# A change to a kernel

A Trainium2 kernel in Tile. Each change is traced through the code before it is run; then its result is given, and at the end why.

## The inputs

From the reference program:

~~~python
D_MODEL = 2048
BATCH = 1
SEQ = 256
DEPTH = 1
MIX_WIDTH = D_MODEL
CHUNK = 128
SGU_HEADS = 8
SGU_WIDTH = MIX_WIDTH // 2
SGU_HEAD_DIM = SGU_WIDTH // SGU_HEADS
RET_HEADS = 8
RET_WIDTH = MIX_WIDTH - SGU_WIDTH
RET_HEAD_DIM = RET_WIDTH // RET_HEADS
IN_WIDTH = 2 * SGU_WIDTH + 4 * RET_WIDTH
D_FF = ((8 * D_MODEL // 3 + 255) // 256) * 256
ROPE_BASE = 10000.0
EPS = 1e-6
kernel_name = "hybrid_sgu_retention_block"
_first_inputs = setup_inputs
_narrow_inputs = setup_inputs
_drawn_inputs = setup_inputs
def setup_inputs(seed: int = 0) -> dict:
    key = jax.random.key(seed)
    ks = jax.random.split(key, 18)
    f = jnp.float32
    n = lambda k, shape, s: jax.random.normal(k, shape, f) * s
    return {
        "x": jax.random.normal(ks[0], (BATCH, SEQ, D_MODEL), f),
        "norm1_g": 1.0 + n(ks[1], (DEPTH, D_MODEL), 0.02),
        "w_in": n(ks[2], (DEPTH, D_MODEL, IN_WIDTH), D_MODEL ** -0.5),
        "sgu_ln_g": 1.0 + n(ks[3], (DEPTH, SGU_HEADS, SGU_HEAD_DIM), 0.02),
        "sgu_ln_b": n(ks[4], (DEPTH, SGU_HEADS, SGU_HEAD_DIM), 0.02),
        "w_spatial": n(ks[5], (DEPTH, SGU_HEADS, CHUNK, CHUNK), CHUNK ** -0.5),
        "b_spatial": 1.0 + n(ks[6], (DEPTH, SGU_HEADS, CHUNK), 0.02),
        "ret_gn_g": 1.0 + n(ks[7], (DEPTH, RET_HEADS, RET_HEAD_DIM), 0.02),
        "ret_gn_b": n(ks[8], (DEPTH, RET_HEADS, RET_HEAD_DIM), 0.02),
        "w_out": n(ks[9], (DEPTH, MIX_WIDTH, D_MODEL), MIX_WIDTH ** -0.5),
        "norm2_g": 1.0 + n(ks[10], (DEPTH, D_MODEL), 0.02),
        "w_gate": n(ks[11], (DEPTH, D_MODEL, D_FF), D_MODEL ** -0.5),
        "w_up": n(ks[12], (DEPTH, D_MODEL, D_FF), D_MODEL ** -0.5),
        "w_down": n(ks[13], (DEPTH, D_FF, D_MODEL), D_FF ** -0.5),
        "final_norm_g": 1.0 + n(ks[14], (D_MODEL,), 0.02),
    }
def setup_inputs(seed=0):
    import zlib
    import numpy as np
    out = dict(_first_inputs(seed))
    spreads = {}
    factors = {'sgu_ln_g': 7.903,
     'sgu_ln_b': 7.821,
     'b_spatial': 5.05,
     'ret_gn_g': 8.0,
     'ret_gn_b': 8.0,
     'norm2_g': 5.061,
     'final_norm_g': 2.783}
    for name, (base, spread) in spreads.items():
        noise = np.random.default_rng([zlib.crc32(name.encode()), seed]).standard_normal(out[name].shape)
        drawn = base * np.exp(spread * noise) if base else spread * noise
        out[name] = __import__('jax').numpy.asarray(drawn.astype(out[name].dtype))
    for name, factor in factors.items():
        out[name] = (out[name] * factor).astype(out[name].dtype)
    return out
def setup_inputs(seed=0):
    out = dict(_narrow_inputs(seed))
    wider = {'sgu_ln_g': 4.13,
     'sgu_ln_b': 4.11,
     'b_spatial': 3.97,
     'ret_gn_g': 4.27,
     'ret_gn_b': 4.52,
     'final_norm_g': 3.13}
    for name, times in wider.items():
        mean = out[name].mean()
        out[name] = (mean + times * (out[name] - mean)).astype(out[name].dtype)
    return out
def setup_inputs(seed=0):
    import zlib
    import numpy as np
    out = dict(_drawn_inputs(seed))
    spreads = {}
    factors = {}
    for name, (base, spread) in spreads.items():
        noise = np.random.default_rng([zlib.crc32(name.encode()), seed]).standard_normal(out[name].shape)
        drawn = base * np.exp(spread * noise) if base else spread * noise
        out[name] = __import__('jax').numpy.asarray(drawn.astype(out[name].dtype))
    for name, factor in factors.items():
        out[name] = (out[name] * factor).astype(out[name].dtype)
    return out
~~~

## The kernel

This version passes the check below.

~~~python
import itertools
from contextlib import ExitStack
import concourse.bass as bass
import concourse.tile as tile
from concourse import mybir
from concourse._compat import with_exitstack
F32 = mybir.dt.float32
F32R = mybir.dt.float32r
I32 = mybir.dt.int32
AF = mybir.ActivationFunctionType
ALU = mybir.AluOpType
PSUM = bass.MemoryType.PSUM
P = 128
S = 256
NT = S // P
D = 2048
KD = D // P
H = 8
SGU = 1024
DFF = 5632
KF = DFF // P
NC = 512
HC = NC // P
HN = NC // 2
NF = DFF // NC
EPS = 1e-6
PAD_BIG = 480
PAD_BASE = 32
SEVEN_GU = (1, 3, 5)
SEVEN_DOWN = (2, 6, 10, 14, 17)
WARM = 10
@with_exitstack
def block_kernel(ctx: ExitStack, tc: tile.TileContext, a: dict, out: bass.AP):
    nc = tc.nc
    big = ctx.enter_context(tc.tile_pool(name="big", bufs=1))
    wp = ctx.enter_context(tc.tile_pool(name="wp", bufs=3))
    base = ctx.enter_context(tc.tile_pool(name="base", bufs=1))
    acc = ctx.enter_context(tc.tile_pool(name="acc", bufs=4, space=PSUM))
    sm = ctx.enter_context(tc.tile_pool(name="sm", bufs=4, space=PSUM))
    def mm(o, l, r, start, stop):
        nc.tensor.matmul(o, lhsT=l, rhs=r, start=start, stop=stop)
    def split(src, cols, step):
        parts = []
        for c in range(0, cols, step):
            hi = wp.tile([P, step], F32R, name="hi", bufs=4, padded_shape=[P, 1024])
            lo = wp.tile([P, step], F32R, name="lo", bufs=4, padded_shape=[P, 1024])
            nc.scalar.copy(hi, src[:, c:c + step])
            nc.vector.tensor_tensor(out=lo, in0=src[:, c:c + step], in1=hi.bitcast(F32), op=ALU.subtract)
            parts.append((hi, lo))
        return parts
    def load_piece(src, step=1024):
        raw = wp.tile([P, 2048], F32, name="raw", bufs=3)
        nc.sync.dma_start(raw, src)
        return split(raw, 2048, step)
    def rsqrt(v, shape, pool, name):
        t = pool.tile([P] + shape, I32, name=name + "t", bufs=2)
        g = pool.tile([P] + shape, I32, name=name + "g", bufs=2)
        nc.vector.tensor_single_scalar(t, v.bitcast(I32), 1, op=ALU.logical_shift_right)
        nc.vector.tensor_scalar(out=g, in0=t, scalar1=-1.0, scalar2=float(0x5F3759DF), op0=ALU.mult, op1=ALU.add)
        y = g.bitcast(F32)
        if shape == [1]:
            vh = pool.tile([P, 1], F32, name=name + "h", bufs=2)
            nc.vector.tensor_single_scalar(vh, v, -0.5, op=ALU.mult)
        for i in range(3):
            w = pool.tile([P] + shape, F32, name=name + "w", bufs=2)
            r = pool.tile([P] + shape, F32, name=name + "r", bufs=6)
            if shape == [1]:
                nc.vector.tensor_scalar(out=w, in0=y, scalar1=y, scalar2=vh, op0=ALU.mult, op1=ALU.mult)
                nc.vector.tensor_scalar(out=r, in0=w, scalar1=1.5, scalar2=y, op0=ALU.add, op1=ALU.mult)
            else:
                nc.vector.tensor_tensor(out=w, in0=y, in1=y, op=ALU.mult)
                nc.vector.scalar_tensor_tensor(out=w, in0=w, scalar=-0.5, in1=v, op0=ALU.mult, op1=ALU.mult)
                nc.vector.scalar_tensor_tensor(out=r, in0=w, scalar=1.5, in1=y, op0=ALU.add, op1=ALU.mult)
            y = r
        return y
    def row_rstd(parts, pool):
        n = parts.shape[1]
        v = pool.tile([P, 1], F32, name="rs_v", bufs=2)
        nc.vector.tensor_reduce(out=v, in_=parts[:, 0:n - 1], op=ALU.add, axis=mybir.AxisListType.X)
        nc.vector.tensor_scalar(out=v, in0=v, scalar1=1.0 / D, scalar2=EPS, op0=ALU.mult, op1=ALU.add)
        w = pool.tile([P, 1], F32, name="rs_u", bufs=2)
        nc.vector.tensor_scalar(
            out=w, in0=parts[:, n - 1:n], scalar1=1.0 / D, scalar2=v, op0=ALU.mult, op1=ALU.add)
        return rsqrt(w, [1], pool, "rs_")
    big.tile([P, PAD_BIG], F32, name="pad_big")
    base.tile([P, PAD_BASE], F32, name="pad_base")
    def row_rstd_end(parts, pool):
        n = parts.shape[1]
        v, w, vh, sd, y, u, r = (pool.tile([P, 1], F32, name=f"re_{i}", bufs=2) for i in range(7))
        nc.vector.tensor_reduce(out=v, in_=parts[:, 0:n - 1], op=ALU.add, axis=mybir.AxisListType.X)
        nc.vector.tensor_scalar(out=v, in0=v, scalar1=1.0 / D, scalar2=EPS, op0=ALU.mult, op1=ALU.add)
        nc.scalar.activation(sd, parts[:, n - 1:n], AF.Sqrt, scale=1.0 / D, bias=v)
        nc.vector.tensor_scalar(out=w, in0=parts[:, n - 1:n], scalar1=1.0 / D, scalar2=v, op0=ALU.mult, op1=ALU.add)
        nc.vector.tensor_single_scalar(vh, w, -0.5, op=ALU.mult)
        nc.vector.reciprocal(y, sd)
        nc.vector.tensor_scalar(out=u, in0=y, scalar1=y, scalar2=vh, op0=ALU.mult, op1=ALU.mult)
        nc.vector.tensor_scalar(out=r, in0=u, scalar1=1.5, scalar2=y, op0=ALU.add, op1=ALU.mult)
        return r
    x_sb = [big.tile([P, D], F32, name=f"x{n}") for n in range(NT)]
    hT = [big.tile([P, 4, 2 * S], F32R, name=f"hT{i}") for i in range(4)]
    mT = [big.tile([P, 4, 2 * S], F32R, name=f"mT{i}") for i in range(4)]
    head = base.tile([P, 2 * KD + 2 * S], F32, name="head")
    cols = head[:, 0:2 * KD]
    ident = base.tile([P, P], F32, name="ident")
    ones = base.tile([P, P], F32, name="ones")
    sq1 = base.tile([P, NT, 4], F32, name="sq1")
    sq2 = base.tile([P, NT, 4], F32, name="sq2")
    sq3 = base.tile([P, NT, 8], F32, name="sq3")
    def gemm_tok(lT, pieces, order, todo=(), apart=0):
        ps = [acc.tile([P, NC], F32, name="acc") for _ in range(NT)]
        todo = dict(todo)
        k_first, k_last = 4 * order[0], 4 * order[-1] + 3
        def row_tile(n, ks):
            for k, wh, wl in ks:
                ah = lT[k // 4][:, k % 4, n * P:(n + 1) * P]
                al = lT[k // 4][:, k % 4, S + n * P:S + (n + 1) * P]
                mm(ps[n], ah, wh, k == k_first, False)
                mm(ps[n], ah, wl, False, False)
                mm(ps[n], al, wh, False, k == k_last)
        kept = []
        for i, g in enumerate(order):
            for f in todo.get(i, ()):
                f()
            parts = pieces(g)
            per = 4 // len(parts)
            ks = [
                (4 * g + per * j + q, hi[:, q * NC:(q + 1) * NC], lo[:, q * NC:(q + 1) * NC])
                for j, (hi, lo) in enumerate(parts) for q in range(per)
            ]
            if i < len(order) - apart:
                for k in ks:
                    for n in range(NT):
                        row_tile(n, [k])
            else:
                kept += ks
        if kept:
            for n in range(NT):
                row_tile(n, kept)
        return ps
    p1 = ExitStack()
    mix = p1.enter_context(tc.tile_pool(name="mix", bufs=1))
    nc.vector.memset(ones, 1.0)
    for _ in range(WARM):
        ps = sm.tile([P, NC], F32, name="sm")
        mm(ps[:, 0:P], ones, ones, True, True)
    warm = mix.tile([P, 1], F32, name="warm")
    nc.scalar.activation(warm, ones[:, 0:1], AF.Silu)
    def work():
        return mix.tile([P, NC], F32, name="work", bufs=22)
    def const8():
        return mix.tile([P, H, P], F32, name="const8", bufs=2)
    first = []
    stage = [x_sb[0][:, 0:2 * NC], x_sb[0][:, 2 * NC:], x_sb[1][:, 0:2 * NC]]
    for g in range(4):
        raw = wp.tile([P, 2048], F32, name="raw", bufs=3)
        def load_w(c, n):
            nc.sync.dma_start(raw[:, c * NC:(c + n) * NC], a["w_in"][0, g][:, c * NC:(c + n) * NC])
        if g == 0:
            xt1 = work()
            xt = [head[:, 2 * KD:2 * KD + 2 * S], xt1]
            nc.sync.dma_start(head, a["head"])
            load_w(0, 1)
            load_w(1, 1)
            nc.sync.dma_start(xt1, a["xT1"])
            load_w(2, 2)
        else:
            xt = [stage[g - 1][:, j * NC:(j + 1) * NC] for j in range(2)]
            nc.sync.dma_start(stage[g - 1], a["xT"][g - 1])
            load_w(0, 2)
            load_w(2, 2)
        parts = []
        for q in range(4):
            src = xt[q // 2][:, q % 2 * S:(q % 2 + 1) * S]
            k = 4 * g + q
            nc.scalar.activation(hT[g][:, q, 0:S], src, AF.Copy, scale=cols[:, k:k + 1])
            nc.vector.scalar_tensor_tensor(
                out=hT[g][:, q, S:2 * S], in0=src, scalar=cols[:, k:k + 1],
                in1=hT[g][:, q, 0:S].bitcast(F32), op0=ALU.mult, op1=ALU.subtract)
            if g == 0:
                parts += split(raw[:, q * NC:(q + 1) * NC], NC, NC)
            elif q % 2:
                parts += split(raw[:, (q - 1) * NC:(q + 1) * NC], 2 * NC, NC if g == 1 else 2 * NC)
        first.append(parts)
    csn = mix.tile([P, NT, 2, 64], F32, name="csn")
    wsT, xi = const8(), const8()
    tril = mix.tile([P, P], F32, name="tril")
    vecs = mix.tile([P, 2 * H], F32, name="vecs")
    bs, zeta = vecs[:, 0:H], vecs[:, H:2 * H]
    gains = {}
    def load_x():
        for n in range(NT):
            nc.sync.dma_start(x_sb[n], a["x"][n * P:(n + 1) * P])
        nc.sync.dma_start(csn, a["csn"])
    def load_gains(i):
        gains[i] = mix.tile([P, 2, SGU], F32, name="gains")
        nc.sync.dma_start(gains[i], a["gains"][2 * i:2 * i + 2].partition_broadcast(P))
    def load_sgu():
        nc.sync.dma_start(wsT, a["wsT"])
        nc.sync.dma_start(tril, a["tril"])
        nc.sync.dma_start(vecs, a["vecs"])
    def mask_sgu():
        nc.vector.tensor_tensor(out=wsT, in0=wsT, in1=tril.unsqueeze(1).broadcast_to([P, H, P]), op=ALU.mult)
    def load_xi():
        nc.sync.dma_start(ident, a["ident"])
        nc.sync.dma_start(xi, a["xi"].partition_broadcast(P))
    def load_decay():
        st["decay"] = const8()
        nc.sync.dma_start(st["decay"], a["decay"])
    def sumsq(src, dst):
        junk = wp.tile([P, NC], mybir.dt.bfloat16, name="junk", bufs=1)
        nc.scalar.activation(junk[:, 0:src.shape[1]], src, AF.Square, accum_out=dst)
    rstd1, cosr, sinr, nsinr = [], [], [], []
    def stats1():
        for n in range(NT):
            for c in range(4):
                sumsq(x_sb[n][:, c * NC:(c + 1) * NC], sq1[:, n, c:c + 1])
            r = base.tile([P, 1], F32, name=f"rstd1_{n}")
            nc.vector.tensor_copy(r, row_rstd(sq1[:, n, :], base))
            rstd1.append(r)
            for lst, src, f in ((cosr, csn[:, n, 0, :], 1.0), (sinr, csn[:, n, 1, :], 1.0), (nsinr, csn[:, n, 1, :], -1.0)):
                t = mix.tile([P, 64], F32, name=f"rot{len(cosr)}{len(sinr)}{len(nsinr)}")
                nc.vector.tensor_scalar(out=t, in0=src, scalar1=r, scalar2=f, op0=ALU.mult, op1=ALU.mult)
                lst.append(t)
    def w_in_pieces(c):
        if c == 0:
            return lambda g: first[g]
        return lambda g: load_piece(a["w_in"][c, g])
    def heads(t):
        return t.rearrange("p (h d) -> p h d", h=HC)
    def norm_stats(srcs, key):
        mv = mix.tile([P, NT, HC, 2], F32, name="mv", bufs=2)
        for n in range(NT):
            s6 = mix.tile([P, HC, 6], F32, name="st", bufs=2)
            for h in range(HC):
                nc.vector.bn_stats(out=s6[:, h, :], in_=srcs[n][:, h * P:(h + 1) * P])
            for h in range(HC):
                nc.vector.bn_aggr(out=mv[:, n, h, :], in_=s6[:, h, :])
        st[key] = mv
    def norm_chain(key):
        mv = st[key]
        v = mix.tile([P, NT, HC], F32, name="var", bufs=2)
        nb = mix.tile([P, NT, HC], F32, name="nb", bufs=2)
        nc.vector.tensor_scalar(out=v, in0=mv[:, :, :, 1], scalar1=EPS, scalar2=None, op0=ALU.add)
        r = rsqrt(v, [NT, HC], mix, "rh_")
        nc.vector.scalar_tensor_tensor(out=nb, in0=mv[:, :, :, 0], scalar=-1.0, in1=r, op0=ALU.mult, op1=ALU.mult)
        st[key] = r, nb
    def norm_apply(srcs, dsts, gi, half, key):
        r, nb = st[key]
        cs = slice(half * NC, (half + 1) * NC)
        for n in range(NT):
            dst = dsts[n]
            for h in range(HC):
                nc.scalar.activation(
                    dst[:, h * P:(h + 1) * P], srcs[n][:, h * P:(h + 1) * P], AF.Identity,
                    bias=nb[:, n, h:h + 1], scale=r[:, n, h:h + 1])
            nc.vector.tensor_tensor(out=dst, in0=dst, in1=gains[gi][:, 0, cs], op=ALU.mult)
            nc.vector.tensor_tensor(out=dst, in0=dst, in1=gains[gi][:, 1, cs], op=ALU.add)
    st = {}
    def scaled(ps, n):
        t = work()
        nc.scalar.activation(t, ps, AF.Copy, scale=rstd1[n])
        return t
    def evac_vs(half, ps):
        for n in range(NT):
            st["vs", half, n] = scaled(ps[n], n)
    def vs_of(half):
        return [st["vs", half, n] for n in range(NT)]
    def stats_vs(half):
        norm_stats(vs_of(half), ("nv", half))
    def chain_vs(half):
        norm_chain(("nv", half))
    def apply_vs(half):
        norm_apply(vs_of(half), vs_of(half), 0, half, ("nv", half))
    def evac_rot(key, half, ps):
        for n in range(NT):
            t = work()
            u = work()
            shape = [P, HC, 2, 64]
            p4, t4, u4 = (z.rearrange("p (h e d) -> p h e d", h=HC, e=2) for z in (ps[n], t, u))
            nc.vector.tensor_tensor(
                out=t4, in0=p4, in1=cosr[n].unsqueeze(1).unsqueeze(1).broadcast_to(shape), op=ALU.mult)
            half_shape = [P, HC, 64]
            nc.vector.tensor_tensor(
                out=u4[:, :, 0, :], in0=p4[:, :, 1, :], in1=nsinr[n].unsqueeze(1).broadcast_to(half_shape), op=ALU.mult)
            nc.vector.tensor_tensor(
                out=u4[:, :, 1, :], in0=p4[:, :, 0, :], in1=sinr[n].unsqueeze(1).broadcast_to(half_shape), op=ALU.mult)
            nc.gpsimd.tensor_tensor(out=t, in0=t, in1=u, op=ALU.add)
            st[key, half, n] = t
    def evac_vr(half, ps):
        for n in range(NT):
            t = scaled(ps[n], n)
            st["vr", half, n] = t
        z = work()
        nc.gpsimd.tensor_tensor(
            out=heads(z), in0=heads(st["vr", half, 0]),
            in1=zeta[:, half * HC:(half + 1) * HC].unsqueeze(2).broadcast_to([P, HC, P]), op=ALU.mult)
        st["vz", half] = z
    def evac_g(half, ps):
        for n in range(NT):
            t = work()
            nc.scalar.activation(t, ps[n], AF.Silu, scale=rstd1[n])
            nc.vector.tensor_tensor(out=t, in0=t, in1=st["on", half, n], op=ALU.mult)
            st["y", H // HC + half, n] = t
    def evac_u(half, ps):
        for n in range(NT):
            t = work()
            nc.vector.scalar_tensor_tensor(
                out=t, in0=ps[n], scalar=rstd1[n], in1=st["mb", half, n], op0=ALU.mult, op1=ALU.mult)
            st["y", half, n] = t
    def sgu(half):
        for n in range(NT):
            ps = sm.tile([P, NC], F32, name="sm")
            v = st["vs", half, n]
            for h in range(HC):
                mm(ps[:, h * P:(h + 1) * P], wsT[:, half * HC + h, :], v[:, h * P:(h + 1) * P], True, True)
            t = work()
            nc.vector.tensor_tensor(
                out=heads(t), in0=heads(ps),
                in1=bs[:, half * HC:(half + 1) * HC].unsqueeze(2).broadcast_to([P, HC, P]), op=ALU.add)
            st["mb", half, n] = t
    def turn(key, half):
        for n in range(NT):
            ps = sm.tile([P, NC], F32, name="sm")
            src = st[key, half, n]
            for h in range(HC):
                nc.tensor.transpose(ps[:, h * P:(h + 1) * P], src[:, h * P:(h + 1) * P], ident)
            t = work()
            nc.scalar.copy(t, ps)
            st[key + "T", half, n] = t
            if key == "q" and n == 1:
                t = work()
                nc.vector.tensor_tensor(
                    out=heads(t), in0=heads(ps), in1=xi[:, half * HC:(half + 1) * HC, :], op=ALU.mult)
                st["qx", half] = t
    def scores(half):
        for n in range(NT):
            ps = sm.tile([P, NC], F32, name="sm")
            q, k = st["qT", half, n], st["kT", half, n]
            for h in range(HC):
                hs = slice(h * P, (h + 1) * P)
                mm(ps[:, hs], k[:, hs], q[:, hs], True, True)
            t = work()
            nc.vector.tensor_tensor(
                out=heads(t), in0=heads(ps), in1=st["decay"][:, half * HC:(half + 1) * HC, :], op=ALU.mult)
            st["sc", half, n] = t
        ps = sm.tile([P, NC], F32, name="sm")
        for h in range(HC):
            hs = slice(h * P, (h + 1) * P)
            mm(ps[:, hs], st["k", half, 0][:, hs], st["vz", half][:, hs], True, True)
        t = work()
        nc.scalar.copy(t, ps)
        st["kv", half] = t
    def attend(half):
        outs = []
        for n in range(NT):
            ps = sm.tile([P, NC], F32, name="sm")
            for h in range(HC):
                hs = slice(h * P, (h + 1) * P)
                mm(ps[:, hs], st["sc", half, n][:, hs], st["vr", half, n][:, hs], True, n == 0)
                if n == 1:
                    mm(ps[:, hs], st["qx", half][:, hs], st["kv", half][:, hs], False, True)
            outs.append(ps)
        st["o", half] = outs
        norm_stats(outs, ("no", half))
    def chain_o(half):
        norm_chain(("no", half))
    def apply_o(half):
        ts = [work() for _ in range(NT)]
        norm_apply(st["o", half], ts, 1, half, ("no", half))
        for n in range(NT):
            st["on", half, n] = ts[n]
    def turn_y(quarter):
        for n in range(NT):
            ps = sm.tile([P, NC], F32, name="sm")
            src = st["y", quarter, n]
            for h in range(HC):
                nc.tensor.transpose(ps[:, h * P:(h + 1) * P], src[:, h * P:(h + 1) * P], ident)
            hi = mT[quarter][:, :, n * P:(n + 1) * P]
            lo = mT[quarter][:, :, S + n * P:S + (n + 1) * P]
            nc.scalar.copy(hi, heads(ps))
            nc.vector.tensor_tensor(out=lo, in0=heads(ps), in1=hi.bitcast(F32), op=ALU.subtract)
    def at(f, *args):
        return lambda: f(*args)
    plan = [
        (lambda ps: evac_vs(0, ps), {}),
        (lambda ps: evac_vs(1, ps), {2: [load_x], 3: [stats1]}),
        (lambda ps: evac_rot("q", 0, ps), {0: [at(load_gains, 0)], 1: [load_sgu], 2: [load_xi], 3: [at(stats_vs, 0)]}),
        (lambda ps: evac_rot("k", 0, ps),
         {0: [mask_sgu], 1: [at(chain_vs, 0)], 2: [at(turn, "q", 0)], 3: [at(apply_vs, 0), at(stats_vs, 1)]}),
        (lambda ps: evac_vr(0, ps),
         {0: [at(sgu, 0), at(chain_vs, 1)], 1: [at(apply_vs, 1)], 2: [at(turn, "k", 0)], 3: [at(sgu, 1), at(load_gains, 1)]}),
        (lambda ps: evac_rot("q", 1, ps), {0: [load_decay], 3: [at(scores, 0)]}),
        (lambda ps: evac_rot("k", 1, ps), {1: [at(attend, 0)], 2: [at(chain_o, 0)], 3: [at(apply_o, 0), at(turn, "q", 1)]}),
        (lambda ps: evac_vr(1, ps), {2: [at(turn, "k", 1)]}),
        (lambda ps: evac_g(0, ps), {2: [at(scores, 1)]}),
        (lambda ps: evac_g(1, ps), {0: [at(attend, 1)], 1: [at(chain_o, 1)], 2: [at(apply_o, 1)], 3: [at(turn_y, 2)]}),
        (lambda ps: evac_u(0, ps), {2: [at(turn_y, 3)]}),
        (lambda ps: evac_u(1, ps), {2: [at(turn_y, 0)]}),
    ]
    waiting = None
    for i, (evac, todo) in enumerate(plan):
        if i == 1:
            todo[3].append(waiting)
        ps = gemm_tok(hT, w_in_pieces(i), range(4), todo)
        if i == 0:
            waiting = lambda ps=ps, evac=evac: evac(ps)
        else:
            evac(ps)
    h2 = hT
    def residual1(c, n, ps, sq):
        xs = x_sb[n][:, c * NC:(c + 1) * NC]
        nc.vector.tensor_tensor(out=xs, in0=ps, in1=xs, op=ALU.add)
        sumsq(xs, sq[:, n, c:c + 1])
    def residual(c, ps, sq):
        for n in range(NT):
            residual1(c, n, ps[n], sq)
    def sums_of(x11, x12, x21, x22, dst):
        t = ff.tile([P, 4, P], F32, name="sums", bufs=1)
        nc.vector.tensor_tensor(out=t[:, 0, :], in0=x21, in1=x22, op=ALU.add)
        nc.vector.tensor_tensor(out=t[:, 1, :], in0=x21, in1=x11, op=ALU.subtract)
        nc.vector.tensor_tensor(out=t[:, 2, :], in0=t[:, 0, :], in1=x11, op=ALU.subtract)
        nc.vector.tensor_tensor(out=t[:, 3, :], in0=x12, in1=t[:, 2, :], op=ALU.subtract)
        nc.scalar.copy(dst[:, 0, :, :], t)
        nc.vector.tensor_tensor(out=dst[:, 1, :, :], in0=t, in1=dst[:, 0, :, :].bitcast(F32), op=ALU.subtract)
    def turn_x(c):
        for half in range(2):
            ps = sm.tile([P, NC], F32, name="sm")
            for j in range(2):
                k = 4 * c + 2 * half + j
                for n in range(NT):
                    nc.tensor.transpose(
                        ps[:, j * S + n * P:j * S + (n + 1) * P], x_sb[n][:, k * P:(k + 1) * P], ident)
            for j in range(2):
                k = 4 * c + 2 * half + j
                g2 = cols[:, KD + k:KD + k + 1]
                src = ps[:, j * S:(j + 1) * S]
                nc.scalar.activation(h2[c][:, 2 * half + j, 0:S], src, AF.Copy, scale=g2)
                nc.vector.scalar_tensor_tensor(
                    out=h2[c][:, 2 * half + j, S:2 * S], in0=src, scalar=g2,
                    in1=h2[c][:, 2 * half + j, 0:S].bitcast(F32), op0=ALU.mult, op1=ALU.subtract)
            p = 2 * c + half
            if p in SEVEN_GU:
                hf = ff.tile([P, 2, S], F32, name="hf", bufs=1)
                for j in range(2):
                    g2 = cols[:, KD + 2 * p + j:KD + 2 * p + j + 1]
                    nc.scalar.activation(hf[:, j, :], ps[:, j * S:(j + 1) * S], AF.Copy, scale=g2)
                sums_of(hf[:, 0, 0:P], hf[:, 1, 0:P], hf[:, 0, P:], hf[:, 1, P:], h2s[p])
    for c in range(4):
        todo = {3: [lambda: turn_y(1)]} if c == 0 else {2: [lambda: turn_x(c - 1)]}
        ps = gemm_tok(mT, lambda g: load_piece(a["w_out"][c, g]), [2, 3, 0, 1], todo)
        residual(c, ps, sq2)
        if c == 0:
            p1.close()
            ff = ctx.enter_context(tc.tile_pool(name="ff", bufs=1))
            h2s = {p: ff.tile([P, 2, 4, P], F32R, name=f"h2s{p}") for p in SEVEN_GU}
    af = [ff.tile([P, 4, S], F32, name=f"af{j}") for j in range(NF)]
    rstd2 = []
    def pair_classic(src):
        return load_piece(src)
    odd = itertools.count()
    def pair_seven(src):
        raw = wp.tile([P, 2048], F32, name="raw", bufs=3)
        nc.sync.dma_start(raw, src)
        b12, b22, b21 = raw[:, 0:NC], raw[:, 2 * NC:3 * NC], raw[:, 3 * NC:]
        t = big.tile([P, 4 * NC], F32, name=f"mT{next(odd) % 2}")
        t13, t24 = t[:, 0:2 * NC], t[:, 2 * NC:]
        (plain,) = split(raw[:, NC:3 * NC], 2 * NC, 2 * NC)
        nc.vector.tensor_tensor(
            out=t13.rearrange("p (b c) -> p b c", b=2), in0=b12.unsqueeze(1).broadcast_to([P, 2, NC]),
            in1=raw[:, NC:3 * NC].rearrange("p (b c) -> p b c", b=2), op=ALU.subtract)
        nc.vector.tensor_tensor(out=t24[:, 0:NC], in0=b22, in1=t13[:, 0:NC], op=ALU.subtract)
        nc.vector.tensor_tensor(out=t24[:, NC:], in0=b21, in1=t24[:, 0:NC], op=ALU.subtract)
        (one,) = split(t13, 2 * NC, 2 * NC)
        (last,) = split(b21, NC, NC)
        (two,) = split(t24, 2 * NC, 2 * NC)
        cut = lambda part, h: tuple(x[:, h * NC:(h + 1) * NC] for x in part)
        return {1: cut(plain, 0), 3: cut(plain, 1), 5: cut(one, 0), 7: cut(one, 1),
                6: cut(two, 0), 4: cut(two, 1), 2: cut(last, 0)}
    def three(bank, left, right, start, stop):
        (lh, ll), (rh, rl) = left, right
        mm(bank, lh, rh, start, False)
        mm(bank, lh, rl, False, False)
        mm(bank, ll, rh, False, stop)
    odd_quad = itertools.count()
    def quad(src, order, seven, left, forms, todo=(), apart=0):
        todo = dict(todo)
        bank = {k: acc.tile([P, NC], F32, name="acc") for k in ("11", "12", "21", "22")}
        begun, mixed = set(), {}
        last7 = max([i for i, p in enumerate(order) if p in seven], default=-1)
        classic_left = [p for p in order if p not in seven]
        if seven:
            for k in (1, 5, 7, 6):
                bank[k] = sm.tile([P, NC], F32, name="sm")
        where = {1: 1, 2: "11", 3: "12", 4: "21", 5: 5, 6: 6, 7: 7}
        def go(b, l, r, stop):
            three(bank[b], l, r, b not in begun, stop)
            begun.add(b)
        kept = []
        for i, p in enumerate(order):
            for f in todo.get(i, ()):
                f()
            if p in seven:
                forms(p, 3)
                right = pair_seven(src(p))
                for k in (1, 3, 5, 7, 2, 6, 4) if i else (1, 5, 7, 6, 3, 2, 4):
                    whole = i == len(order) - 1 if isinstance(where[k], str) else i == last7
                    go(where[k], forms(p, k), right[k], whole)
                if i == last7:
                    t = big.tile([P, 4, NC], F32, name=f"mT{2 + next(odd_quad) % 2}")
                    t1, v, w, z = (t[:, i, :] for i in range(4))
                    nc.scalar.copy(t1, bank[1])
                    nc.vector.tensor_tensor(out=v, in0=bank[6], in1=t1, op=ALU.add)
                    nc.vector.tensor_tensor(out=w, in0=bank[5], in1=v, op=ALU.add)
                    nc.vector.tensor_tensor(out=z, in0=bank[7], in1=w, op=ALU.add)
                    nc.vector.tensor_tensor(out=v, in0=bank[7], in1=v, op=ALU.add)
                    mixed = {"11": t1, "12": w, "21": v, "22": z}
                continue
            (h0, l0), (h1, l1) = pair_classic(src(p))
            cut = lambda h, l, c: (h[:, c * NC:(c + 1) * NC], l[:, c * NC:(c + 1) * NC])
            right = {"12": cut(h0, l0, 0), "11": cut(h0, l0, 1), "22": cut(h1, l1, 0), "21": cut(h1, l1, 1)}
            todo_rows = [(p, right, i == len(order) - 1)]
            if i >= len(order) - apart:
                kept += todo_rows
                if i < len(order) - 1:
                    continue
                todo_rows, kept = kept, []
            if len(todo_rows) == 1:
                steps = [(r, c, todo_rows[0], m) for r in "12" for m in "12" for c in "12"]
            else:
                steps = [(r, c, row, m) for r in "12" for c in "12" for row in todo_rows for m in "12"]
            tail = [t for t in steps if len(todo_rows) > 1 and t[0] + t[1] == "22"]
            for r, c, (p_, right_, end), m in steps[:len(steps) - len(tail)]:
                go(r + c, left(p_, r + m), right_[m + c], end and m == "2")
            for h in range(2):
                hs = slice(h * HN, (h + 1) * HN)
                for r, c, (p_, right_, end), m in tail:
                    three(bank[r + c][:, hs], left(p_, r + m), [z[:, hs] for z in right_[m + c]], False, end and h == 1 and m == "2")
        return bank, mixed
    def left_of(hi_lo):
        def left(p, rm):
            r, m = int(rm[0]) - 1, int(rm[1]) - 1
            return hi_lo(2 * p + m, r)
        return left
    def h2_at(k, r):
        h = h2[k // 4][:, k % 4, :]
        return h[:, r * P:(r + 1) * P], h[:, S + r * P:S + (r + 1) * P]
    h2_left = left_of(h2_at)
    def h2_forms(p, k):
        if k in (1, 2, 4):
            return h2_left(p, {1: "11", 2: "12", 4: "22"}[k])
        j = {5: 0, 7: 1, 6: 2, 3: 3}[k]
        return h2s[p][:, 0, j, :], h2s[p][:, 1, j, :]
    def finish_up(j, bank, mixed):
        rows = []
        for r in range(NT):
            g, u = bank[f"{r + 1}1"], bank[f"{r + 1}2"]
            if mixed:
                gs, us = mixed[f"{r + 1}1"], mixed[f"{r + 1}2"]
                nc.vector.tensor_tensor(out=gs, in0=g, in1=gs, op=ALU.add)
                nc.vector.tensor_tensor(out=us, in0=u, in1=us, op=ALU.add)
                g, u = gs, us
            sg = ff.tile([P, NC], F32, name="sg", bufs=2)
            t = u if mixed else ff.tile([P, NC], F32, name="ar", bufs=4)
            nc.scalar.activation(sg, g, AF.Silu, scale=rstd2[r])
            nc.vector.scalar_tensor_tensor(out=t, in0=u, scalar=rstd2[r], in1=sg, op0=ALU.mult, op1=ALU.mult)
            rows.append(t)
        return rows
    def turn_a(j, rows):
        for half in range(2):
            ps = sm.tile([P, NC], F32, name="sm")
            for q in range(2):
                f = 2 * half + q
                for n in range(NT):
                    nc.tensor.transpose(ps[:, q * S + n * P:q * S + (n + 1) * P], rows[n][:, f * P:(f + 1) * P], ident)
            nc.scalar.copy(af[j][:, 2 * half:2 * half + 2, :], ps.rearrange("p (q t) -> p q t", q=2))
    def norm2():
        for n in range(NT):
            r = base.tile([P, 1], F32, name=f"rstd2_{n}")
            nc.vector.tensor_copy(r, row_rstd(sq2[:, n, :], base))
            rstd2.append(r)
    waiting = None
    for j in range(NF):
        todo = {}
        if j == 0:
            todo[5] = [lambda: turn_x(3), norm2]
        else:
            todo[6] = [waiting]
        bank, mixed = quad(lambda p: a["w_gu"][j, p], range(KD // 2), SEVEN_GU, h2_left, h2_forms, todo)
        rows = finish_up(j, bank, mixed)
        waiting = lambda j=j, rows=rows: turn_a(j, rows)
    gf = big.tile([P, D], F32, name="hT3")
    nc.gpsimd.dma_start(gf, a["gf"].partition_broadcast(P))
    def ready_sqrt():
        t = ff.tile([P, 1], F32, name="warm_sqrt")
        nc.scalar.activation(t, sq3[:, 0, 0:1], AF.Sqrt)
    def a_split():
        made = {}
        def at(k, r):
            j = k // 4
            if j not in made:
                h = big.tile([P, 2, 4, S], F32R, name=f"hT{next(odd) % 3}")
                hi, lo = h[:, 0], h[:, 1]
                nc.scalar.copy(hi, af[j])
                nc.vector.tensor_tensor(out=lo, in0=af[j], in1=hi.bitcast(F32), op=ALU.subtract)
                made[j] = hi, lo
            return tuple(x[:, k % 4, r * P:(r + 1) * P] for x in made[j])
        return left_of(at)
    def a_forms(left):
        made = {}
        def forms(p, k):
            if k in (1, 2, 4):
                return left(p, {1: "11", 2: "12", 4: "22"}[k])
            if p not in made:
                made[p] = ff.tile([P, 2, 4, P], F32R, name=f"h2s{SEVEN_GU[len(made) % len(SEVEN_GU)]}")
                q = 2 * p % 4
                x0, x1 = af[p // 2][:, q, :], af[p // 2][:, q + 1, :]
                sums_of(x0[:, 0:P], x1[:, 0:P], x0[:, P:], x1[:, P:], made[p])
            j = {5: 0, 7: 1, 6: 2, 3: 3}[k]
            return made[p][:, 0, j, :], made[p][:, 1, j, :]
        return forms
    def finish(n, early):
        r = row_rstd_end(sq3[:, n, :], base)
        rows = out[n * P:(n + 1) * P]
        c01, c2, c3 = (x_sb[n][:, b * NC:e * NC] for b, e in ((0, 2), (2, 3), (3, 4)))
        nc.scalar.activation(c01, c01, AF.Copy, scale=r)
        nc.scalar.dma_start(rows[:, 0:2 * NC], c01)
        if early is None:
            nc.vector.scalar_tensor_tensor(
                out=c2, in0=c2, scalar=r, in1=gf[:, 2 * NC:3 * NC], op0=ALU.mult, op1=ALU.mult)
        else:
            nc.vector.tensor_single_scalar(c2, early, r, op=ALU.mult)
        nc.sync.dma_start(rows[:, 2 * NC:3 * NC], c2)
        nc.vector.scalar_tensor_tensor(
            out=c3, in0=c3, scalar=r, in1=gf[:, 3 * NC:], op0=ALU.mult, op1=ALU.mult)
        nc.sync.dma_start(rows[:, 3 * NC:], c3)
    for c in range(2):
        todo = {1: [waiting]} if c == 0 else {4: [ready_sqrt]}
        left = a_split()
        bank, mixed = quad(
            lambda p: a["w_down"][c, p], range(KF // 2), SEVEN_DOWN, left, a_forms(left), todo, 2 if c else 0)
        for n in range(NT):
            for m in range(2):
                xs = x_sb[n][:, (2 * c + m) * NC:(2 * c + m + 1) * NC]
                nc.vector.tensor_tensor(out=xs, in0=xs, in1=mixed[f"{n + 1}{m + 1}"], op=ALU.add)
        for n in range(NT):
            for m in range(2):
                for h in range(2):
                    q = 4 * c + 2 * m + h
                    xs = x_sb[n][:, q * HN:(q + 1) * HN]
                    nc.vector.tensor_tensor(
                        out=xs, in0=bank[f"{n + 1}{m + 1}"][:, h * HN:(h + 1) * HN], in1=xs, op=ALU.add)
                    sumsq(xs, sq3[:, n, q:q + 1])
                if n == 1 and c == 1 and m == 0:
                    early = ff.tile([P, NC], F32, name="sg", bufs=2)
                    nc.vector.tensor_tensor(
                        out=early, in0=x_sb[n][:, 2 * NC:3 * NC], in1=gf[:, 2 * NC:3 * NC], op=ALU.mult)
            if c == 1:
                finish(n, early if n else None)
        if c == 0:
            for m in range(2):
                for n in range(NT):
                    xs = x_sb[n][:, m * NC:(m + 1) * NC]
                    nc.gpsimd.tensor_tensor(out=xs, in0=xs, in1=gf[:, m * NC:(m + 1) * NC], op=ALU.mult)
_PLAN = [2, 3, 4, 6, 8, 5, 7, 9, 10, 11, 0, 1]
def _chunks(w, order=None):
    k, n = w.shape
    w = w.reshape(k // 512, 4, P, n // NC, NC)
    if order is not None:
        w = w[:, :, :, order]
    return w.transpose(3, 0, 2, 1, 4).reshape(n // NC, k // 512, P, 4 * NC)
def _pairs(w1, w2):
    import numpy as np
    k, n = w1.shape
    w = np.stack([np.asarray(v).reshape(k // 256, 2, P, n // NC, NC) for v in (w2, w1)])
    return w.transpose(4, 1, 3, 2, 0, 5).reshape(n // NC, k // 256, P, 4 * NC)
def _constants():
    import numpy as np
    f = np.float32
    half = P // 2
    e = (np.arange(half, dtype=f) / f(half)).astype(np.float64)
    inv = (f(1) / np.power(10000.0, e).astype(f)).astype(f)
    ang = np.arange(S, dtype=f)[:, None] * inv[None, :]
    csn = np.stack([np.cos(ang), np.sin(ang)], axis=1).astype(f)
    csn = csn.reshape(NT, P, 2, half).transpose(1, 0, 2, 3)
    lg = np.log1p(-np.exp2(-5.0 - np.arange(H)))
    idx = np.arange(P, dtype=np.float64)
    diff = idx[None, :] - idx[:, None]
    scale = P ** -0.5
    decay = np.where(diff[:, None, :] >= 0, np.exp(np.maximum(diff, 0)[:, None, :] * lg[None, :, None]), 0.0) * scale
    zeta = np.exp((P - 1.0 - idx)[:, None] * lg[None, :]) * scale
    xi = np.exp((idx + 1.0)[None, :] * lg[:, None])
    return {
        "csn": csn,
        "decay": decay.astype(f),
        "zeta": zeta.astype(f),
        "xi": xi.astype(f),
        "tril": (diff >= 0).astype(f),
        "ident": np.eye(P, dtype=f),
    }
def kernel(x, norm1_g, w_in, sgu_ln_g, sgu_ln_b, w_spatial, b_spatial, ret_gn_g, ret_gn_b,
           w_out, norm2_g, w_gate, w_up, w_down, final_norm_g):
    import numpy as np
    import concourse.bacc as bacc
    from concourse.bass_utils import run_bass_kernel_spmd
    c = _constants()
    x2 = np.asarray(x)[0]
    xT = x2.T.reshape(KD, P, S)
    def side(v):
        return v.transpose(1, 0, 2).reshape(P, len(v) * S)
    def col(v):
        return np.asarray(v).reshape(KD, P).T
    arrays = {
        "x": x2,
        "xT1": side(xT[2:4]),
        "xT": np.stack([side(xT[4 * g:4 * g + 4]) for g in range(1, 4)]),
        "head": np.concatenate([col(norm1_g[0]), col(norm2_g[0]), side(xT[0:2])], axis=1),
        "w_in": _chunks(np.asarray(w_in)[0], _PLAN),
        "w_out": _chunks(np.asarray(w_out)[0]),
        "w_gu": _pairs(np.asarray(w_gate)[0], np.asarray(w_up)[0]),
        "w_down": _pairs(*(np.asarray(w_down)[0].reshape(DFF, 2, 2, NC)[:, :, i].reshape(DFF, D // 2) for i in range(2))),
        "wsT": np.asarray(w_spatial)[0].transpose(2, 0, 1),
        "vecs": np.concatenate([np.asarray(b_spatial)[0].T, c["zeta"]], axis=1),
        "gains": np.stack([np.asarray(v)[0].reshape(SGU) for v in (sgu_ln_g, sgu_ln_b, ret_gn_g, ret_gn_b)]),
        "gf": np.asarray(final_norm_g),
        "csn": c["csn"],
        "decay": c["decay"],
        "xi": c["xi"],
        "tril": c["tril"],
        "ident": c["ident"],
    }
    nc = bacc.Bacc("TRN2", target_bir_lowering=False, num_devices=1)
    feeds, args = {}, {}
    for name, v in arrays.items():
        v = np.ascontiguousarray(v)
        feeds[f"in_{name}"] = v
        args[name] = nc.dram_tensor(f"in_{name}", v.shape, mybir.dt.from_np(v.dtype), kind="ExternalInput").ap()
    out = nc.dram_tensor("out_0", (S, D), F32, kind="ExternalOutput").ap()
    with tile.TileContext(nc) as tc:
        block_kernel(tc, args, out)
    r = run_bass_kernel_spmd(nc, [feeds], core_ids=[0])
    return r.results[0]["out_0"].reshape(1, S, D)
~~~

## The check

Each version is built for the chip and then run in the instruction-level simulator with its race detector on. The run must end, and the outputs must be finite and agree with the reference within bounds. A version can fail by a data race, a semaphore race, a deadlock, NaN or inf, wrong values, a read of memory that it has not written, or a refusal by the build. The simulator fills memory that was never written with NaN and refuses most reads of bytes that still belong to an earlier tile. Tile gives a tile its slot at its first write; tiles of one tag take their slots in the order in which the code first writes them, while other ready work may be reordered; a deadlock over slots is found when the kernel is built.

## Change 1, to the kernel above

~~~diff
--- before.py
+++ after.py
@@ -24,10 +24,10 @@
 HN = NC // 2
 NF = DFF // NC
 EPS = 1e-6
-PAD_BIG = 480
+PAD_BIG = 224
 PAD_BASE = 32
-SEVEN_GU = (1, 3, 5)
-SEVEN_DOWN = (2, 6, 10, 14, 17)
+SEVEN_GU = (0, 2, 4, 5)
+SEVEN_DOWN = ((2, 5, 7, 10, 12, 15, 17), (17, 15, 12, 10, 8, 6, 4))
 WARM = 10
 @with_exitstack
 def block_kernel(ctx: ExitStack, tc: tile.TileContext, a: dict, out: bass.AP):
@@ -35,15 +35,15 @@
     big = ctx.enter_context(tc.tile_pool(name="big", bufs=1))
     wp = ctx.enter_context(tc.tile_pool(name="wp", bufs=3))
     base = ctx.enter_context(tc.tile_pool(name="base", bufs=1))
-    acc = ctx.enter_context(tc.tile_pool(name="acc", bufs=4, space=PSUM))
+    acc = ctx.enter_context(tc.tile_pool(name="acc", bufs=2, space=PSUM))
     sm = ctx.enter_context(tc.tile_pool(name="sm", bufs=4, space=PSUM))
     def mm(o, l, r, start, stop):
         nc.tensor.matmul(o, lhsT=l, rhs=r, start=start, stop=stop)
     def split(src, cols, step):
         parts = []
         for c in range(0, cols, step):
-            hi = wp.tile([P, step], F32R, name="hi", bufs=4, padded_shape=[P, 1024])
-            lo = wp.tile([P, step], F32R, name="lo", bufs=4, padded_shape=[P, 1024])
+            hi = wp.tile([P, step], F32R, name="hi", bufs=6, padded_shape=[P, 1024])
+            lo = wp.tile([P, step], F32R, name="lo", bufs=6, padded_shape=[P, 1024])
             nc.scalar.copy(hi, src[:, c:c + step])
             nc.vector.tensor_tensor(out=lo, in0=src[:, c:c + step], in1=hi.bitcast(F32), op=ALU.subtract)
             parts.append((hi, lo))
@@ -107,7 +107,8 @@
     sq2 = base.tile([P, NT, 4], F32, name="sq2")
     sq3 = base.tile([P, NT, 8], F32, name="sq3")
     def gemm_tok(lT, pieces, order, todo=(), apart=0):
-        ps = [acc.tile([P, NC], F32, name="acc") for _ in range(NT)]
+        ps = acc.tile([P, NT, NC], F32, name="acc")
+        ps = [ps[:, n, :] for n in range(NT)]
         todo = dict(todo)
         k_first, k_last = 4 * order[0], 4 * order[-1] + 3
         def row_tile(n, ks):
@@ -415,7 +416,7 @@
         for n in range(NT):
             residual1(c, n, ps[n], sq)
     def sums_of(x11, x12, x21, x22, dst):
-        t = ff.tile([P, 4, P], F32, name="sums", bufs=1)
+        t = ff.tile([P, 4, P], F32, name="sg", bufs=2)
         nc.vector.tensor_tensor(out=t[:, 0, :], in0=x21, in1=x22, op=ALU.add)
         nc.vector.tensor_tensor(out=t[:, 1, :], in0=x21, in1=x11, op=ALU.subtract)
         nc.vector.tensor_tensor(out=t[:, 2, :], in0=t[:, 0, :], in1=x11, op=ALU.subtract)
@@ -440,7 +441,7 @@
                     in1=h2[c][:, 2 * half + j, 0:S].bitcast(F32), op0=ALU.mult, op1=ALU.subtract)
             p = 2 * c + half
             if p in SEVEN_GU:
-                hf = ff.tile([P, 2, S], F32, name="hf", bufs=1)
+                hf = ff.tile([P, 2, S], F32, name="sg", bufs=2)
                 for j in range(2):
                     g2 = cols[:, KD + 2 * p + j:KD + 2 * p + j + 1]
                     nc.scalar.activation(hf[:, j, :], ps[:, j * S:(j + 1) * S], AF.Copy, scale=g2)
@@ -484,7 +485,8 @@
     odd_quad = itertools.count()
     def quad(src, order, seven, left, forms, todo=(), apart=0):
         todo = dict(todo)
-        bank = {k: acc.tile([P, NC], F32, name="acc") for k in ("11", "12", "21", "22")}
+        bank = {k: acc.tile([P, 2, NC], F32, name="acc") for k in "12"}
+        bank.update({k + c: bank[k][:, int(c) - 1, :] for k in "12" for c in "12"})
         begun, mixed = set(), {}
         last7 = max([i for i, p in enumerate(order) if p in seven], default=-1)
         classic_left = [p for p in order if p not in seven]
@@ -507,13 +509,13 @@
                     go(where[k], forms(p, k), right[k], whole)
                 if i == last7:
                     t = big.tile([P, 4, NC], F32, name=f"mT{2 + next(odd_quad) % 2}")
-                    t1, v, w, z = (t[:, i, :] for i in range(4))
+                    t1, w, v, z = (t[:, i, :] for i in range(4))
                     nc.scalar.copy(t1, bank[1])
                     nc.vector.tensor_tensor(out=v, in0=bank[6], in1=t1, op=ALU.add)
                     nc.vector.tensor_tensor(out=w, in0=bank[5], in1=v, op=ALU.add)
                     nc.vector.tensor_tensor(out=z, in0=bank[7], in1=w, op=ALU.add)
                     nc.vector.tensor_tensor(out=v, in0=bank[7], in1=v, op=ALU.add)
-                    mixed = {"11": t1, "12": w, "21": v, "22": z}
+                    mixed = {"11": t1, "12": w, "21": v, "22": z, "1": t[:, 0:2, :], "2": t[:, 2:4, :]}
                 continue
             (h0, l0), (h1, l1) = pair_classic(src(p))
             cut = lambda h, l, c: (h[:, c * NC:(c + 1) * NC], l[:, c * NC:(c + 1) * NC])
@@ -556,8 +558,8 @@
             g, u = bank[f"{r + 1}1"], bank[f"{r + 1}2"]
             if mixed:
                 gs, us = mixed[f"{r + 1}1"], mixed[f"{r + 1}2"]
-                nc.vector.tensor_tensor(out=gs, in0=g, in1=gs, op=ALU.add)
-                nc.vector.tensor_tensor(out=us, in0=u, in1=us, op=ALU.add)
+                both = mixed[f"{r + 1}"]
+                nc.vector.tensor_tensor(out=both, in0=bank[f"{r + 1}"], in1=both, op=ALU.add)
                 g, u = gs, us
             sg = ff.tile([P, NC], F32, name="sg", bufs=2)
             t = u if mixed else ff.tile([P, NC], F32, name="ar", bufs=4)
@@ -582,42 +584,47 @@
     for j in range(NF):
         todo = {}
         if j == 0:
-            todo[5] = [lambda: turn_x(3), norm2]
+            todo[4] = [lambda: turn_x(3)]
+            todo[5] = [norm2]
         else:
             todo[6] = [waiting]
-        bank, mixed = quad(lambda p: a["w_gu"][j, p], range(KD // 2), SEVEN_GU, h2_left, h2_forms, todo)
+        bank, mixed = quad(lambda p: a["w_gu"][j, p], range(KD // 2), SEVEN_GU[:3 + j % 2], h2_left, h2_forms, todo)
         rows = finish_up(j, bank, mixed)
         waiting = lambda j=j, rows=rows: turn_a(j, rows)
     gf = big.tile([P, D], F32, name="hT3")
-    nc.gpsimd.dma_start(gf, a["gf"].partition_broadcast(P))
     def ready_sqrt():
         t = ff.tile([P, 1], F32, name="warm_sqrt")
         nc.scalar.activation(t, sq3[:, 0, 0:1], AF.Sqrt)
-    def a_split():
-        made = {}
-        def at(k, r):
-            j = k // 4
-            if j not in made:
-                h = big.tile([P, 2, 4, S], F32R, name=f"hT{next(odd) % 3}")
-                hi, lo = h[:, 0], h[:, 1]
-                nc.scalar.copy(hi, af[j])
-                nc.vector.tensor_tensor(out=lo, in0=af[j], in1=hi.bitcast(F32), op=ALU.subtract)
-                made[j] = hi, lo
-            return tuple(x[:, k % 4, r * P:(r + 1) * P] for x in made[j])
-        return left_of(at)
-    def a_forms(left):
-        made = {}
-        def forms(p, k):
-            if k in (1, 2, 4):
-                return left(p, {1: "11", 2: "12", 4: "22"}[k])
-            if p not in made:
-                made[p] = ff.tile([P, 2, 4, P], F32R, name=f"h2s{SEVEN_GU[len(made) % len(SEVEN_GU)]}")
-                q = 2 * p % 4
-                x0, x1 = af[p // 2][:, q, :], af[p // 2][:, q + 1, :]
-                sums_of(x0[:, 0:P], x1[:, 0:P], x0[:, P:], x1[:, P:], made[p])
-            j = {5: 0, 7: 1, 6: 2, 3: 3}[k]
-            return made[p][:, 0, j, :], made[p][:, 1, j, :]
-        return forms
+    split_a, sums_a = {}, {}
+    turn_h, turn_s = itertools.count(), itertools.count()
+    def a_at(k, r):
+        j = k // 4
+        if j not in split_a:
+            i = next(turn_h)
+            h = big.tile([P, 2, 4, S], F32R, name=f"hT{i % 3 if i < NF else (1, 0, 2)[(i - NF) % 3]}")
+            hi, lo = h[:, 0], h[:, 1]
+            nc.scalar.copy(hi, af[j])
+            nc.vector.tensor_tensor(out=lo, in0=af[j], in1=hi.bitcast(F32), op=ALU.subtract)
+            split_a[j] = hi, lo
+        return tuple(x[:, k % 4, r * P:(r + 1) * P] for x in split_a[j])
+    left_a = left_of(a_at)
+    def a_forms(p, k):
+        if k in (1, 2, 4):
+            return left_a(p, {1: "11", 2: "12", 4: "22"}[k])
+        if p not in sums_a:
+            i, n = next(turn_s), len(SEVEN_DOWN[0])
+            tag = SEVEN_GU[i % 4 if i < n else (n - 1 - (i - n)) % 4]
+            sums_a[p] = ff.tile([P, 2, 4, P], F32R, name=f"h2s{tag}")
+            q = 2 * p % 4
+            x0, x1 = af[p // 2][:, q, :], af[p // 2][:, q + 1, :]
+            sums_of(x0[:, 0:P], x1[:, 0:P], x0[:, P:], x1[:, P:], sums_a[p])
+        j = {5: 0, 7: 1, 6: 2, 3: 3}[k]
+        return sums_a[p][:, 0, j, :], sums_a[p][:, 1, j, :]
+    def load_gf(c, n):
+        cs = slice(c * NC, (c + n) * NC)
+        nc.sync.dma_start(gf[:, cs], a["gf"][cs].partition_broadcast(P))
+        for t in x_sb if c < 2 else []:
+            nc.gpsimd.tensor_tensor(out=t[:, cs], in0=t[:, cs], in1=gf[:, cs], op=ALU.mult)
     def finish(n, early):
         r = row_rstd_end(sq3[:, n, :], base)
         rows = out[n * P:(n + 1) * P]
@@ -634,10 +641,14 @@
             out=c3, in0=c3, scalar=r, in1=gf[:, 3 * NC:], op0=ALU.mult, op1=ALU.mult)
         nc.sync.dma_start(rows[:, 3 * NC:], c3)
     for c in range(2):
-        todo = {1: [waiting]} if c == 0 else {4: [ready_sqrt]}
-        left = a_split()
+        todo = {1: [waiting]} if c == 0 else {3: [at(load_gf, 0, 1)], 4: [ready_sqrt], 8: [at(load_gf, 1, 1)], 12: [at(load_gf, 2, 2)]}
+        if c:
+            for j in range(NF - 3):
+                del split_a[j]
+            for p in SEVEN_DOWN[0][:-4]:
+                del sums_a[p]
         bank, mixed = quad(
-            lambda p: a["w_down"][c, p], range(KF // 2), SEVEN_DOWN, left, a_forms(left), todo, 2 if c else 0)
+            lambda p: a["w_down"][c, p], range(KF // 2)[::-1 if c else 1], SEVEN_DOWN[c], left_a, a_forms, todo, 2 if c else 0)
         for n in range(NT):
             for m in range(2):
                 xs = x_sb[n][:, (2 * c + m) * NC:(2 * c + m + 1) * NC]
@@ -656,11 +667,6 @@
                         out=early, in0=x_sb[n][:, 2 * NC:3 * NC], in1=gf[:, 2 * NC:3 * NC], op=ALU.mult)
             if c == 1:
                 finish(n, early if n else None)
-        if c == 0:
-            for m in range(2):
-                for n in range(NT):
-                    xs = x_sb[n][:, m * NC:(m + 1) * NC]
-                    nc.gpsimd.tensor_tensor(out=xs, in0=xs, in1=gf[:, m * NC:(m + 1) * NC], op=ALU.mult)
 _PLAN = [2, 3, 4, 6, 8, 5, 7, 9, 10, 11, 0, 1]
 def _chunks(w, order=None):
     k, n = w.shape
@@ -728,7 +734,7 @@
         "tril": c["tril"],
         "ident": c["ident"],
     }
-    nc = bacc.Bacc("TRN2", target_bir_lowering=False, num_devices=1)
+    nc = bacc.Bacc("TRN2", target_bir_lowering=False, num_devices=1, dynamic_dma_scratch_size=1024)
     feeds, args = {}, {}
     for name, v in arrays.items():
         v = np.ascontiguousarray(v)
~~~

### Trace

**1. The diff, in order.**
- Constants: `PAD_BIG` 480→224; `SEVEN_GU` now (0,2,4,5); `SEVEN_DOWN` is two tuples, the second descending.
- `acc`: 4 one-bank buffers become 2 two-bank buffers. Tags `hi`, `lo`: 4→6 slots.
- `gemm_tok`: one [P,2,512] PSUM tile, sliced per row tile.
- `sums` and `hf` move to tag `sg` (2 slots).
- `quad`: banks are halves of two tiles; `t1, w, v, z` reordered; new keys "1" and "2" in `mixed`.
- `finish_up`: one add of [P,2,512] per row.
- GU loop: `turn_x(3)` at step 4, `norm2` at step 5, `SEVEN_GU[:3 + j % 2]`.
- `gf`: loaded in three sync DMAs, with the gpsimd multiplies moved into quad c=1.
- Down: `split_a` and `sums_a` persist across both quads; c=1 runs `p` from 21 to 0.
- `dynamic_dma_scratch_size=1024`.

**2. SBUF space, in bytes per partition.** Small tiles are counted at 32.
- big: 896 + 2·8192 + 8·8192 = 82816.
- wp: raw 24576, hi 24576, lo 24576, junk 1024 = 74752.
- base: 128 + 2176 + 512 + 512 + 128 for the three `sq` tiles + 36 small tiles at 32 (1152) = 4608.
- mix: work 45056, const8 8192, gains 8192, csn 1024, tril 512, vecs 64, six rot 1536, warm 32, statistics 832 = 65440.
- ff: four h2s 16384, eleven af 45056, sg 4096, warm_sqrt 32 = 65568. `ar` is never made, since `mixed` is always filled.

The peak is 82816+74752+4608+65568 = 227744. The Trainium skill gives 224 KiB active and a 16 KiB descriptor carveout. With 1024 reserved, 229376−1024 = 228352, leaving at most 608. The old sum is 15360 lower against a limit 15360 lower, so the margin is the same. It fits, if the argument means bytes per partition, as the matching margins suggest.

**3. Does any DMA still need the scratch?** The removed `nc.gpsimd.dma_start(gf, ...)` was the only DMA issued from gpsimd. Every remaining `dma_start` is on `nc.sync` or `nc.scalar`, and the skill says HWDGE has no SBUF descriptor ring. The smaller scratch has no user.

**4. PSUM.** acc takes 2·2 banks and sm 4: eight. `ps[:, n, :]` is 512 fp32, exactly one bank, so each matmul and its start flag stay in one bank. `bank.update` builds "11" to "22" before updating; `int(c) - 1` selects the half. The `begun` keys remain per bank, so no start clears another group's bits. In `finish_up` the wide add has one PSUM input, `bank["1"]`, and one SBUF input, `both`; multi-bank reads are allowed.

**5. Do two acc slots deadlock?** Gemm 0 holds slot 0 until `waiting` runs in gemm 1 at step 3; gemm 1 holds slot 1. Gemm 2 takes slot 0 after that evacuation. In quad j=0, tile "1" is first written through "12" (k=3) and tile "2" through "21" (k=4), matching slots freed by `residual`. Quad j+1 needs only the adds of `finish_up(j)`, which do not wait for j+1. No cycle.

**6. `mixed`.** Slots are t1=0, w=1, v=2, z=3. Key "1" covers 0:2, namely "11"=t1 and "12"=w; key "2" covers 2:4, "21"=v and "22"=z. w reads v before v is overwritten, in program order. Values match the old arithmetic.

**7. sm against `turn_x(3)`.** At j=0, banks 1,5,7,6 occupy all four sm slots from p=0. `turn_x(3)` sits at step 4, before p=4, and needs an sm slot. Does p=4 need its result? `h2_forms(4, …)` reads k=8,9 in `h2[2]` and `h2s[4]`, both from `turn_x(2)`. `last7` is 4 for (0,2,4), so the copies and adds after p=4 free the banks while the transposes wait; p=4 is other ready work and shares no tag with `turn_x(3)`, since 6 and 7 are not in `SEVEN_GU`. `h2[3]` is first read at p=6. For odd j, `last7`=5 and `turn_a` comes at 6. In down c=0, `turn_a(10)` at step 1 precedes the first seven at p=2. Closed.

**8. `sg` with two slots.** `turn_x(2)` writes hf, sums for p=4, then hf, sums for p=5. The second hf waits for the four sums of the first, which need only the first sums slot. `finish_up`, down sums and `early` follow in code order; none holds a slot while waiting for a third. All of `h2s[0,2,4,5]` are made in `turn_x(0..2)`, before j=0.

**9. Persisting splits.** c=0: j=0..10 take hT0,1,2,…; j=8→hT2, 9→hT0, 10→hT1. c=1 deletes 0..7 and keeps 8,9,10. Order p=21,20 reads j=10; 19,18 j=9; 17,16 j=8. At p=15, j=7 has i=11, giving hT1, whose last reader was p=20. j=6→hT0, j=5→hT2, j=4→hT1, and on to j=0. Each new tile follows the last read of the one it replaces.

**10. Persisting sums.** c=0: p=2,5,7,10,12,15,17 take h2s0,2,4,5,0,2,4. 2,5,7 are deleted; 10,12,15,17 occupy h2s5,0,2,4. c=1: p=8 has i=7, (6)%4=2→h2s4, 17's tile; p=6→index 1, 15's; p=4→index 0, 12's. Those are read earlier in the descending order. No stale tile is read.

**11. Reversed quad.** `range(22)[::-1]` enumerates; `last7` is i=17 (p=4). `apart=2` keeps p=1,0, both classic with j=0; they hold 4 of 6 hi/lo slots. First matmuls at p=21 are classic and start every bank. Stop falls at i=21.

**12. `gf`.** `load_gf(0,1)` at 3 and `(1,1)` at 8 write columns 0:1024 and multiply both `x_sb` rows there once, after c=0's `sumsq` in program order, tracked as a write after read. `(2,2)` at 12 writes 1024:2048, read by `early` and `finish`. `gf` reuses hT3, whose `h2[3]` readers ended in the GU loop; every read column is written first. Here `at` is the outer helper; the shadowing inner one is gone.

**13. Precision.** More blocks use the seven-product form (3 or 4 of 8, then 7 of 22), still with hi/lo products. The error grows modestly; the bound is not printed.

**14. Forecast.** No fault was found. The riskiest new access is the reuse of kept tiles in the reversed quad, closed by `(1, 0, 2)[(i - NF) % 3]` and `(n - 1 - (i - n)) % 4`. The residual risks are the tight space and the numerical bound. A pass is expected.

Verdict before the run: it passes the check (chance of passing: 86 in 100).

### Result

The version passed the check. It also gave the right result on a Trainium2 chip.

## Why change 1 passed

A near version read memory that it had not written, or went out of bounds:

~~~text
RuntimeError: Attempt to read data for sbuf tensor hT3_6864 (id: 1226) accessed memory that's potentially conflicting with
  - hT3_77 (line 100, id: 11)
~~~

From that version to this one:

~~~diff
--- before.py
+++ after.py
@@ -624,4 +624,6 @@
         cs = slice(c * NC, (c + n) * NC)
         nc.sync.dma_start(gf[:, cs], a["gf"][cs].partition_broadcast(P))
+        for t in x_sb if c < 2 else []:
+            nc.gpsimd.tensor_tensor(out=t[:, cs], in0=t[:, cs], in1=gf[:, cs], op=ALU.mult)
     def finish(n, early):
         r = row_rstd_end(sq3[:, n, :], base)
@@ -666,9 +668,4 @@
             if c == 1:
                 finish(n, early if n else None)
-        if c == 0:
-            for m in range(2):
-                for n in range(NT):
-                    xs = x_sb[n][:, m * NC:(m + 1) * NC]
-                    nc.gpsimd.tensor_tensor(out=xs, in0=xs, in1=gf[:, m * NC:(m + 1) * NC], op=ALU.mult)
 _PLAN = [2, 3, 4, 6, 8, 5, 7, 9, 10, 11, 0, 1]
 def _chunks(w, order=None):
~~~

One place where this change can break is `gf`. The change removes the single up-front load and fetches the row in three pieces inside the c=1 quad, through `load_gf` at steps 3, 8 and 12. The rule comes from the code and the message: bytes of a reused tag must be written under the new tile before they are read.

In the passing version the multiplies of `x_sb` by `gf[:, cs]` stand in `load_gf`, right after the DMA that writes the same `cs`. `gf` columns 1024:2048 are written at step 12, before `early` and `finish` read them after the quad.

The near version kept the multiplies in the `if c == 0:` block, which the code reaches before any `load_gf` call. There `gf`, tagged hT3, had no bytes of its own. The message says so: tensor `hT3_6864` is read where `hT3_77`, the earlier tile of that tag, may still lie. Moving the multiply behind its load is the only difference. What the near version would read on a chip was not run.

The trace in hindsight. The forecast was right. Step 12 decided it: each read column of `gf` is written first, and the multiply follows its own load.

Step 11 is false in "start every bank": p=21 starts only the four acc banks; sm banks 1, 5, 6, 7 start at p=17, the first seven block. "Stop falls at i=21" likewise holds only for the acc banks; the sm banks stop at i=17. Neither changes the outcome.

The byte sums recount to 227744 and the margin to at most 608. Step 2 guessed the unit of the scratch argument; the build succeeding shows the kernel fits. Step 7 is false in "shares no tag": p=4 accumulates into banks 1, 5, 7 and 6, which carry the tag sm that the transposes of `turn_x(3)` also need. What holds is that those four banks were first written at p=0, so p=4 needs no new sm slot. The step also relied on ready work being reordered, and the pass shows no deadlock. Step 13 rested on an unprinted bound, which the pass settles for the checked inputs.

To carry over. When a single load into a reused tag is split and moved later, list every read of that tile and check that each comes after the piece that writes its columns, in code order.
